# A change to a kernel

A Trainium2 kernel in Tile for eight cores. Each change is traced through the code before it is run; then its result is given, and at the end why.

## The inputs

From the reference program:

~~~python
D_MODEL = 1024
BATCH = 1
SEQ = 128
DEPTH = 1
DEC_BATCH = 1
DEC_SEQ = 1024
PAST_LEN = 128
GRID_W = 64
N_HEADS_A = 8
HEAD_K = 128
HEAD_V = 128
D_A = N_HEADS_A * HEAD_V
N_GROUPS_B = 4
GROUP_B = 128
D_B = N_GROUPS_B * GROUP_B
CHUNK = 32
EPS = 1e-6
SPLITS = (D_A, 2 * D_A, 3 * D_A, 4 * D_A, 5 * D_A, 5 * D_A + D_B, 5 * D_A + 2 * D_B,
          5 * D_A + 2 * D_B + D_MODEL)
D_IN = 5 * D_A + 2 * D_B + 2 * D_MODEL
kernel_name = "hgrn2_fnet_gated_diffusion_step"
_drawn_inputs = setup_float32
def setup_float32(seed: int = 0) -> dict:
    key = jax.random.key(0)
    ks = jax.random.split(key, 16)
    D = D_MODEL
    f32 = jnp.float32
    return {
        "x_prompt": jax.random.normal(ks[0], (BATCH, SEQ, D), f32),
        "x_sample": jax.random.normal(ks[1], (DEC_BATCH, DEC_SEQ, D), f32),
        "state_hgrn": 0.3 * jax.random.normal(ks[2], (DEC_BATCH, DEPTH, 2, N_HEADS_A, HEAD_K, HEAD_V), f32),
        "c": jax.random.normal(ks[3], (DEC_BATCH, D), f32),
        "c_ctx": jax.random.normal(ks[4], (D,), f32),
        "norm_w": 1.0 + 0.01 * jax.random.normal(ks[5], (DEPTH, D), f32),
        "w_ada": 0.5 * D ** -0.5 * jax.random.normal(ks[6], (DEPTH, D, 3 * D), f32),
        "b_ada": 0.02 * jax.random.normal(ks[7], (DEPTH, 3 * D), f32),
        "w_in": D ** -0.5 * jax.random.normal(ks[8], (DEPTH, D, D_IN), f32),
        "lb_raw": 0.5 * jax.random.normal(ks[9], (DEPTH, 2, D_A), f32),
        "gnorm_w": 1.0 + 0.01 * jax.random.normal(ks[10], (DEPTH, D_A), f32),
        "w_pa": D_A ** -0.5 * jax.random.normal(ks[11], (DEPTH, D_A, D), f32),
        "w_pb": D_B ** -0.5 * jax.random.normal(ks[12], (DEPTH, D_B, D), f32),
        "w_o": D ** -0.5 * jax.random.normal(ks[13], (DEPTH, D, D), f32),
        "final_norm_w": 1.0 + 0.01 * jax.random.normal(ks[14], (D,), f32),
    }
def setup_float32(seed=0):
    import zlib
    import numpy as np
    out = dict(_drawn_inputs(seed))
    spreads = {}
    factors = {'state_hgrn': 200.0, 'norm_w': 16.872, 'gnorm_w': 200.0, 'final_norm_w': 179.858}
    for name, (base, spread) in spreads.items():
        noise = np.random.default_rng([zlib.crc32(name.encode()), seed]).standard_normal(out[name].shape)
        drawn = base * np.exp(spread * noise) if base else spread * noise
        out[name] = __import__('jax').numpy.asarray(drawn.astype(out[name].dtype))
    for name, factor in factors.items():
        out[name] = (out[name] * factor).astype(out[name].dtype)
    return out
def setup_inputs():
    return {k: jnp.asarray(v).astype(jnp.bfloat16) for k, v in setup_float32(0).items()}
~~~

## The kernel

This version passes the check below. Lines that stand in the diff are not repeated here, as marked.

~~~python
import numpy as np
# ... lines 2 to 7 stand in the diff
AF = mybir.ActivationFunctionType
ALU = mybir.AluOpType
ALL = ("core_a", "core_b", "hbm")
EPS = 1e-6
T = 1152
NCH = 9
# ... lines 14 to 19 stand in the diff
        "gnorm_w": (None, ALL),
    }
def _tables():
    bf = ml_dtypes.bfloat16
    nf = 256
    freqs = 1.0 / (10000.0 ** (np.arange(nf, dtype=np.float64) / nf))
    def emb(n):
        a = np.arange(n, dtype=np.float64)[:, None] * freqs[None, :]
        return np.concatenate([np.sin(a), np.cos(a)], axis=-1).astype(bf)
    def dft(n, scale):
        j = np.arange(n)
        a = 2 * np.pi * ((j[:, None] * j[None, :]) % n) / n
        return (np.cos(a) * scale), (np.sin(a) * scale)
    cl, sl = dft(1024, 1 / 32.0)
    cp, sp = dft(128, 1 / np.sqrt(128.0))
    cc, sc = dft(128, 1 / np.sqrt(128.0))
    chan = np.concatenate(
        [cc.reshape(128, 2, 64), -sc.reshape(128, 2, 64)], axis=2
    ).transpose(1, 0, 2)
    s = np.arange(32)
    masks = np.zeros((6, 32, 32), np.uint8)
    masks[0] = np.eye(32)
    for i, m in enumerate((1, 2, 4, 8, 16)):
        same = (s[:, None] // (2 * m)) == (s[None, :] // (2 * m))
# ... lines 44 to 65 stand in the diff
    tab = {k: nc.inline_tensor(v, name="tab_" + k) for k, v in _tables().items()}
    y_prompt, y_sample, new_state = outs
    w_in = ins["w_in"]
    xs_d = ins["x_sample"]
    xp_d = ins["x_prompt"]
    from contextlib import ExitStack
    with ExitStack() as es:
        sb = es.enter_context(tc.sbuf_pool(name="sb", bufs=1))
# ... lines 74 to 154 stand in the diff
        nc.scalar.activation(csig[:], pc[:], AF.Sigmoid)
        csil = sb.tile([128, 8, 2], BF, name="csil")
        nc.vector.tensor_mul(
            csil[:].rearrange("p k v -> p v k"), csig[:].rearrange("p (v k) -> p v k", v=2), pc[:].rearrange("p (v k) -> p v k", v=2)
        )
        pm = bank([2, 384])
        for k in range(8):
            nc.tensor.matmul(pm[:], csil[:, k, :], wada[:, k, :], start=k == 0, stop=k == 7)
        mrow = sb.tile([2, 384], F32, name="mrow")
        nc.vector.tensor_add(mrow[:], pm[:], bada[:])
        mall = sb.tile([16, 384], F32, name="mall")
        with tc.collective(replica_groups=GROUPS, shared_outs=[mall[:]], sems=1) as cc:
            inc = cc.remote_dma_broadcast_einops(mall[:], mrow[:], remote_sem=cc.sems[0], repeat="R p c -> S (R p) c")
            cc.wait_inc(cc.sems[0], inc, acquire=[mall[:]])
        pmt = bank([128, 3, 16])
        for j in range(3):
            nc.tensor.transpose(pmt[:, j, :], mall[:, j * 128 : j * 128 + 128], identf[:])
        modt = sb.tile([128, 2, 24], F32, name="modt")
        for v in range(2):
            nc.vector.tensor_copy(
                modt[:, v, :].rearrange("p (r j) -> p j r", j=3), pmt[:].rearrange("p j (r v) -> p j r v", v=2)[:, :, :, v]
            )
        amul = sb.tile([128, 2, 8], F32, name="amul")
        for v in range(2):
# ... lines 179 to 224 stand in the diff
        qp_b = sb.tile([128, T], BF, name="qp_b")
        ksum = sb.tile([128, T], BF, name="ksum")
        za = sb.tile([128, T], BF, name="za")
# ... lines 228 to 296 stand in the diff
            kb_l, kb_r = lr(ks_b)
            if m <= 16:
                qc = wk.tile([128, T], BF, name="qc")
                kc = wk.tile([128, T], BF, name="kc")
                qc_l, qc_r = lr(qc)
                kc_l, kc_r = lr(kc)
                nc.vector.tensor_copy(qc_r, qf_r)
                nc.gpsimd.tensor_copy(qc_l, qb_l)
                nc.vector.tensor_copy(kc_l, kf_l)
                nc.scalar.copy(kc_r, kb_r)
                diag_level(li + 1, kc, qc)
            elif m == 32:
# ... lines 309 to 320 stand in the diff
            else:
# ... lines 322 to 337 stand in the diff
                        eng(
# ... lines 339 to 364 stand in the diff
                for n in range(nn):
                    nc.tensor.transpose(p[:, n, :], kk[:, (c0 + n) * 128 : (c0 + n) * 128 + 128], ident[:])
                nc.scalar.copy(kt[:, c0 : c0 + nn, :], p[:, 0:nn, :])
        stb = sb.tile([128, 2, 8, 128], BF, name="stb")
        stf = [s0[:, 0, :], s0[:, 1, :]]
# ... lines 370 to 376 stand in the diff
                n = st if d == 0 else 7 - st
# ... lines 378 to 433 stand in the diff
            p = bank([128, 512])
            for n in range(t0 // 128, (t0 + nn) // 128):
                o = p[:, n * 128 - t0 : n * 128 - t0 + 128]
                nc.tensor.matmul(o, vt[:, n, :], attf[:, n, :], start=True, stop=n == 8)
# ... lines 438 to 487 stand in the diff
            for d in range(nd):
                c0 = (d0 + d) * 128
                for k in range(8):
                    nc.tensor.matmul(po[:, d, :], wo[:, k, c0 : c0 + 128], mg[:, k, :], start=k == 0, stop=k == 7)
                q = d0 + d
                nc.vector.scalar_tensor_tensor(
                    z[:, q, 0:128], po[:, d, 0:128], modt[:, 0, 16 + q : 17 + q], xot[:, q, 0:128], op0=ALU.mult, op1=ALU.add
                )
                nc.vector.scalar_tensor_tensor(
                    z[:, q, 128:144], po[:, d, 128:144], modt[:, 1, 16 + q : 17 + q], xot[:, q, 128:144], op0=ALU.mult, op1=ALU.add
                )
        ys = cpool.tile([128, 1024], BF, name="ys")
        yp = cpool.tile([16, 1024], BF, name="yp")
        for (y, lo, n) in ((ys, 0, 128), (yp, 128, 16)):
            p = bank([128, 1024], BF)
            for k in range(8):
                nc.tensor.transpose(p[0:n, k * 128 : k * 128 + 128], z[:, k, lo : lo + n], ident[:])
            junk = wk.tile([128, 1024], BF, name="junk")
            s2 = wk.tile([128, 1], F32, name="s2")
            nc.scalar.activation(junk[0:n, :], p[0:n, :], AF.Square, accum_out=s2[0:n, :])
            s3 = wk.tile([128, 1], F32, name="s3")
            nc.vector.tensor_scalar(s3[0:n, :], s2[0:n, :], 1.0 / 1024, EPS, op0=ALU.mult, op1=ALU.add)
            nc.gpsimd.tensor_tensor(s3[0:n, :], s3[0:n, :], nhalf[0:n, 0:1], op=ALU.pow)
            nc.vector.scalar_tensor_tensor(y[:], p[0:n, :], s3[0:n, :], fnw[0:n, :], op0=ALU.mult, op1=ALU.mult)
        ysall = wpa
        ypall = wo[0:16]
        with tc.collective(replica_groups=GROUPS, shared_outs=[ysall[:], ypall], sems=2) as cc:
            i1 = cc.remote_dma_broadcast_einops(ysall[:], ys[:], remote_sem=cc.sems[0], repeat="R p f -> S p R f")
            i2 = cc.remote_dma_broadcast_einops(ypall, yp[:], remote_sem=cc.sems[1], repeat="R p f -> S p R f")
            cc.wait_inc(cc.sems[0], i1, acquire=[ysall[:]])
            cc.wait_inc(cc.sems[1], i2, acquire=[ypall])
        nc.sync.dma_start(out=y_sample[0].rearrange("(r p) f -> p r f", p=128), in_=ysall[:])
        nc.scalar.dma_start(out=y_prompt[0].rearrange("(r p) f -> p r f", p=16), in_=ypall)
~~~

## The check

Each version is built for the chip and then run in the instruction-level simulator with its race detector on. The run must end, and the outputs must be finite and agree with the reference within bounds. A version can fail by a data race, a semaphore race, a deadlock, NaN or inf, wrong values, a read of memory that it has not written, or a refusal by the build. The simulator fills memory that was never written with NaN and refuses most reads of bytes that still belong to an earlier tile. Tile gives a tile its slot at its first write; tiles of one tag take their slots in the order in which the code first writes them, while other ready work may be reordered; a deadlock over slots is found when the kernel is built. The race detector takes semaphore waits and drains, with what follows from them, as order. Queue order serves between TensorE's matmuls and transposes, except in the row-tile case below; on another engine it does not order a compute instruction's write after an earlier compute instruction's read, whatever the distance. It also counts as data races, when nothing orders them, two engines on one PSUM bank and 32-partition quadrant, reads included; two matmuls from different row tiles of one tiling mode into one bank and quadrant; and two Pool instructions in which different Q7 cores both read or both write the same 16 partitions, the cores being counted from each operand's start partition. A wait on an engine's compute instruction covers its earlier compute instructions. Most reads of SBUF or PSUM bytes last written under another tensor's name are refused, padding included.

## Change 1, to the kernel above

~~~diff
--- before.py
+++ after.py
@@ -2,6 +2,8 @@
 import ml_dtypes
 import concourse.bass as bass
 from concourse import mybir
+from concourse.libnrt import PhysicalAddress
+from concourse.replica_groups import get_dma_mask_from_physical, logical_to_physical_core_id
 BF = mybir.dt.bfloat16
 F32 = mybir.dt.float32
 U8 = mybir.dt.uint8
@@ -14,6 +16,7 @@
 GROUPS = [list(range(8))]
 def input_shard_spec():
     return {
+        "x_sample": (None, ALL, None),
         "w_ada": (None, None, ALL),
         "b_ada": (None, ALL),
         "state_hgrn": (None, None, None, ALL, None, None),
@@ -44,22 +47,50 @@
         diff = (s[:, None] // m) != (s[None, :] // m)
         masks[i + 1] = same & diff
     masks = np.tile(masks.transpose(1, 0, 2), (4, 1, 1))
-    sel = np.zeros((16, 16, 128), np.float32)
-    for r in range(16):
-        sel[r, r, :] = 1.0
+    chan = np.stack([np.concatenate([chan[e][64 * (1 - e) : 64 * (2 - e)], chan[e][64 * e : 64 * e + 64]]) for e in range(2)])
     fl = np.zeros((1024, 1040))
     fl[:, 0:513] = cl[:, 0:513]
     fl[:, 520:1032] = sl[:, 0:512]
     return {
         "posr": emb(16),
-        "posc": emb(64),
+        "posc": np.tile(emb(64), (2, 1)),
         "fl": fl.astype(bf),
         "cp": np.concatenate([cp, sp], axis=1).astype(bf),
         "chan": np.ascontiguousarray(chan).astype(bf),
         "masks": np.ascontiguousarray(masks),
+        "perm": np.eye(128)[:, [32 * (p % 4) + p // 4 for p in range(128)]].astype(bf),
         "ident": np.eye(128).astype(bf),
         "identf": np.eye(16).astype(np.float32),
     }
+def _arms(tc):
+    for arm in tc.SwitchCoreId([mybir.EngineType.Pool], n=128):
+        me = arm.logical % 8
+        phys = [logical_to_physical_core_id(arm.logical - me + r, arm.node_id_4, trn_type="TRN2") for r in range(8)]
+        yield me, [PhysicalAddress.from_phys(p) for p in phys], [get_dma_mask_from_physical(arm.pa.phys, p) for p in phys]
+def split_engines(me, legal):
+    free = 0xFFFF
+    masks = {}
+    for r in sorted(range(8), key=lambda r: (bin(legal[r]).count("1"), (r - me) % 8)):
+        got = [1 << e for e in range(16) if legal[r] & free & (1 << e)][:2]
+        assert len(got) == 2
+        masks[r] = sum(got)
+        free &= ~masks[r]
+    return masks
+def exchange(tc, cc, sem, pieces):
+    for me, pa, legal in _arms(tc):
+        masks = split_engines(me, legal)
+        cc.remote_dma_fused(
+            [
+                bass.RemoteDMATransfer(
+                    dma_engine_mask=masks[r],
+                    pieces=[
+                        ([bass.Src(src)], [bass.Dst(dst, rid=pa[r].rid, pnc=pa[r].pnc, write_sem=sem.sem)])
+                        for src, dst in pieces(me, r)
+                    ],
+                )
+                for r in range(8)
+            ]
+        )
 def kernel(tc, ins, outs):
     nc = tc.nc
     pid = nc.partition_id()
@@ -74,81 +105,95 @@
         wk = es.enter_context(tc.sbuf_pool(name="wk", bufs=2))
         pa_cm = tc.sbuf_pool(name="pa", bufs=1)
         ap_ = pa_cm.__enter__()
-        ps = es.enter_context(tc.psum_pool(name="ps", bufs=8))
-        def bank(shape, dt=F32):
-            return ps.tile(shape, dt, tag="b", name="bank")
-        ident = sb.tile([128, 128], BF, name="ident")
-        nc.scalar.dma_start(out=ident[:], in_=tab["ident"][:, :])
-        identf = sb.tile([16, 16], F32, name="identf")
-        nc.scalar.dma_start(out=identf[:], in_=tab["identf"][:, :])
+        px_cm = tc.sbuf_pool(name="px", bufs=1)
+        px = px_cm.__enter__()
+        ps = es.enter_context(tc.psum_pool(name="ps", bufs=4))
+        def bank(shape, dt=F32, tag="s"):
+            return ps.tile(shape, dt, tag=tag, name="bank")
+        xt = sb.tile([128, 1024], BF, name="xt")
+        nc.sync.dma_start(out=xt[:], in_=xs_d[0])
         cvec = sb.tile([16, 128], BF, name="cvec")
         nc.scalar.dma_start(out=cvec[0:8, :], in_=ins["c"][0, :].rearrange("(k p) -> k p", p=128))
         nc.scalar.dma_start(out=cvec[8:16, :], in_=ins["c_ctx"][:].rearrange("(k p) -> k p", p=128))
-        wada = ap_.tile([128, 8, 384], BF, name="wada")
-        nc.scalar.dma_start(out=wada[:], in_=ins["w_ada"][0].rearrange("(k p) m -> p k m", p=128))
-        bada = sb.tile([2, 384], BF, name="bada")
-        for v in range(2):
-            nc.scalar.dma_start(out=bada[v : v + 1, :], in_=ins["b_ada"][:, :])
+        ident = sb.tile([128, 128], BF, name="ident")
+        nc.scalar.dma_start(out=ident[:], in_=tab["ident"][:, :])
         posc = sb.tile([128, 512], BF, name="posc")
-        posr = ap_.tile([128, 8, 512], BF, name="posr")
+        nc.sync.dma_start(out=posc[:], in_=tab["posc"][:, :])
+        wada = px.tile([128, 8, 384], BF, name="wada")
+        nc.sync.dma_start(out=wada[:], in_=ins["w_ada"][0].rearrange("(k p) m -> p k m", p=128))
+        rown = px.tile([128, 512], BF, name="rown")
         for h in range(2):
-            nc.sync.dma_start(out=posc[h * 64 : h * 64 + 64, :], in_=tab["posc"][:, :])
-            nc.sync.dma_start(
-                out=posr[h * 64 : h * 64 + 64, :, :],
-                in_=tab["posr"][:, :].rearrange("(i h) f -> h i f", h=2)[h : h + 1].broadcast_to([64, 8, 512]),
-            )
-        xt = ap_.tile([128, 9, 1024], BF, name="xt")
-        for i in range(8):
-            nc.sync.dma_start(out=xt[:, i, :], in_=xs_d[0, i * 128 : i * 128 + 128, :])
-        nc.sync.dma_start(out=xt[:, 8, :], in_=xp_d[0])
-        def wseg(col, n, name):
-            t = ap_.tile([128, 8, n], BF, name=name)
-            nc.sync.dma_start(out=t[:], in_=w_in[0, :, bass.ds(col, n)].rearrange("(k p) c -> p k c", p=128))
-            return t
-        w_q = wseg(pid * 128, 128, "w_q")
-        w_ff = wseg(pid * 128 + 1024, 128, "w_ff")
-        w_fb = wseg(pid * 128 + 2048, 128, "w_fb")
-        w_v = wseg(pid * 128 + 3072, 128, "w_v")
-        w_za = wseg(pid * 128 + 4096, 128, "w_za")
-        w_u = wseg((pid // 2) * 128 + 5120, 128, "w_u")
-        w_zb = wseg(pid * 64 + 5632, 64, "w_zb")
-        w_ga = wseg(pid * 128 + 6144, 128, "w_ga")
-        w_gb = wseg(pid * 128 + 7168, 128, "w_gb")
-        def col128(src, n, name, dt=BF):
-            t = sb.tile([128, n], dt, name=name)
-            nc.scalar.dma_start(out=t[:], in_=src.rearrange("(k p) -> p k", p=128))
-            return t
-        nw_b = col128(ins["norm_w"][0, :], 8, "nw_b")
-        gn_b = sb.tile([128, 1], BF, name="gn_b")
-        nc.scalar.dma_start(out=gn_b[:], in_=ins["gnorm_w"][0, :].unsqueeze(1))
-        s0 = sb.tile([128, 2, 128], BF, name="s0")
-        nc.scalar.dma_start(out=s0[:], in_=ins["state_hgrn"][0, 0, :, 0].rearrange("d c v -> c d v"))
-        masks = sb.tile([128, 6, 32], U8, name="masks")
-        nc.scalar.dma_start(out=masks[:], in_=tab["masks"][:, :, :])
-        chan = sb.tile([128, 128], BF, name="chan")
-        nc.scalar.dma_start(out=chan[:], in_=tab["chan"][bass.ds(pid % 2, 1), :, :].rearrange("a p c -> p (a c)"))
-        cp = sb.tile([128, 256], BF, name="cp")
-        nc.scalar.dma_start(out=cp[:], in_=tab["cp"][:, :])
-        xown = sb.tile([128, 1024], BF, name="xown")
-        nc.scalar.dma_start(out=xown[:], in_=xs_d[0, bass.ds(pid * 128, 128), :])
-        xpown = sb.tile([16, 1024], BF, name="xpown")
-        nc.scalar.dma_start(out=xpown[:], in_=xp_d[0, bass.ds(pid * 16, 16), :])
-        rown = sb.tile([128, 512], BF, name="rown")
-        for h in range(2):
-            nc.scalar.dma_start(
+            nc.gpsimd.dma_start(
                 out=rown[h * 64 : h * 64 + 64, :],
                 in_=tab["posr"][bass.ds(pid * 2 + h, 1), :].broadcast_to([64, 512]),
             )
-        fl = ap_.tile([128, 8, 1040], BF, name="fl")
-        nc.sync.dma_start(out=fl[:], in_=tab["fl"][:, :].rearrange("(k p) c -> p k c", p=128))
-        fnw = sb.tile([128, 1024], BF, name="fnw")
-        nc.scalar.dma_start(out=fnw[:], in_=ins["final_norm_w"][:].unsqueeze(0).broadcast_to([128, 1024]))
+        xp = px.tile([128, 1024], BF, name="xp")
+        nc.sync.dma_start(out=xp[:], in_=xp_d[0])
+        bada = sb.tile([2, 384], BF, name="bada")
+        nc.scalar.dma_start(out=bada[:], in_=ins["b_ada"][:, :].broadcast_to([2, 384]))
+        identf = sb.tile([16, 16], F32, name="identf")
+        nc.scalar.dma_start(out=identf[:], in_=tab["identf"][:, :])
+        nw_b = sb.tile([128, 8], BF, name="nw_b")
+        nc.scalar.dma_start(out=nw_b[:], in_=ins["norm_w"][0, :].rearrange("(k p) -> p k", p=128))
+        def wseg(segs, name):
+            t = ap_.tile([128, 8, 128], BF, name=name)
+            c0 = 0
+            for col, n in segs:
+                nc.sync.dma_start(
+                    out=t[:, :, c0 : c0 + n], in_=w_in[0, :, bass.ds(col, n)].rearrange("(k p) c -> p k c", p=128)
+                )
+                c0 += n
+            return t
+        w_ff = wseg([(pid * 128 + 1024, 128)], "w_ff")
+        w_fb = wseg([(pid * 128 + 2048, 128)], "w_fb")
+        w_q = wseg([(pid * 128, 128)], "w_q")
+        w_uz = wseg([(pid * 64 + 5632, 64), (pid * 64 + 5120, 64)], "w_uz")
+        w_v = wseg([(pid * 128 + 3072, 128)], "w_v")
+        masks = sb.tile([128, 6, 32], U8, name="masks")
+        nc.sync.dma_start(out=masks[:], in_=tab["masks"][:, :, :])
+        perm = sb.tile([128, 128], BF, name="perm")
+        nc.sync.dma_start(out=perm[:], in_=tab["perm"][:, :])
+        w_ga = wseg([(pid * 128 + 6144, 128)], "w_ga")
+        w_gb = wseg([(pid * 128 + 7168, 128)], "w_gb")
+        chan = sb.tile([128, 128], BF, name="chan")
+        nc.sync.dma_start(out=chan[:], in_=tab["chan"][bass.ds(pid % 2, 1), :, :].rearrange("a p c -> p (a c)"))
+        cp = sb.tile([128, 256], BF, name="cp")
+        nc.sync.dma_start(out=cp[:], in_=tab["cp"][:, :])
+        w_za = wseg([(pid * 128 + 4096, 128)], "w_za")
+        s0 = sb.tile([128, 2, 128], BF, name="s0")
+        nc.sync.dma_start(out=s0[:], in_=ins["state_hgrn"][0, 0, :, 0].rearrange("d c v -> c d v"))
+        gn_b = sb.tile([128, 1], BF, name="gn_b")
+        nc.sync.dma_start(out=gn_b[:], in_=ins["gnorm_w"][0, :].unsqueeze(1))
+        wpb = sb.tile([128, 4, 1024], BF, name="wpb")
+        nc.sync.dma_start(out=wpb[:], in_=ins["w_pb"][0].rearrange("(k p) c -> p k c", p=128))
+        wpa = sb.tile([128, 8, 1024], BF, name="wpa")
+        nc.sync.dma_start(out=wpa[:], in_=ins["w_pa"][0].rearrange("(k p) c -> p k c", p=128))
         nhalf = sb.tile([128, 9], F32, name="nhalf")
         nc.vector.memset(nhalf[:], -0.5)
         onesm = sb.tile([128, 128], BF, name="onesm")
         nc.vector.memset(onesm[:], 1.0 / 128.0)
         epsc = sb.tile([128, 1], F32, name="epsc")
         nc.vector.memset(epsc[:], EPS)
+        def normed(x, name):
+            junk = wk.tile([128, 1024], BF, name="junk")
+            ss = sb.tile([128, 1], F32, name="ss_" + name)
+            nc.scalar.activation(junk[:], x[:], AF.Square, accum_out=ss[:])
+            rstd = sb.tile([128, 1], F32, name="rstd_" + name)
+            nc.vector.tensor_scalar(rstd[:], ss[:], 1.0 / 1024, EPS, op0=ALU.mult, op1=ALU.add)
+            nc.gpsimd.tensor_tensor(rstd[:], rstd[:], nhalf[:, 0:1], op=ALU.pow)
+            xn = wk.tile([128, 1024], BF, name="xn")
+            nc.vector.tensor_scalar(xn[:], x[:], rstd[:], None, op0=ALU.mult)
+            pt = bank([128, 8, 128], BF)
+            for k in range(8):
+                nc.tensor.transpose(pt[:, k, :], xn[:, k * 128 : k * 128 + 128], ident[:])
+            return pt
+        nc.vector.tensor_add(xt[:, 512:1024], xt[:, 512:1024], posc[:])
+        nc.vector.tensor_add(xt[:, 0:512], xt[:, 0:512], rown[:])
+        pt = normed(xt, "s")
+        xg = px.tile([128, 8, 128], BF, name="xg")
+        nc.vector.tensor_copy(xg[:, 0:4], pt[:, 0:4])
+        nc.scalar.copy(xg[:, 4:8], pt[:, 4:8])
+        xall = px.tile([128, 8, 8, 128], BF, name="xall")
         pc = bank([128, 16], BF)
         nc.tensor.transpose(pc[:], cvec[:], ident[0:16, 0:16])
         csig = sb.tile([128, 16], F32, name="csig")
@@ -179,46 +224,46 @@
             nc.vector.scalar_tensor_tensor(
                 amul[:, v, :], modt[:, v, 8:16], 1.0, nw_b[:], op0=ALU.add, op1=ALU.mult
             )
+        with tc.collective(replica_groups=GROUPS, shared_outs=[xall[:]], sems=1) as cc:
+            inc = cc.remote_dma_broadcast_einops(xall[:], xg[:], remote_sem=cc.sems[0], repeat="R p k t -> S p R k t")
+            cc.wait_inc(cc.sems[0], inc, acquire=[xall[:]])
         ht = sb.tile([128, 8, T], BF, name="ht")
-        ss = sb.tile([128, 9], F32, name="ss")
-        rstd = sb.tile([128, 9], F32, name="rstd")
-        xn = xt
-        def norm_tile(i):
-            if i < 8:
-                nc.vector.tensor_add(xt[:, i, 0:512], xt[:, i, 0:512], posr[:, i, :])
-                nc.vector.tensor_add(xt[:, i, 512:1024], xt[:, i, 512:1024], posc[:])
-            junk = wk.tile([128, 1024], BF, name="junk")
-            nc.scalar.activation(junk[:], xt[:, i, :], AF.Square, accum_out=ss[:, i : i + 1])
-            nc.vector.tensor_scalar(rstd[:, i : i + 1], ss[:, i : i + 1], 1.0 / 1024, EPS, op0=ALU.mult, op1=ALU.add)
-            nc.gpsimd.tensor_tensor(rstd[:, i : i + 1], rstd[:, i : i + 1], nhalf[:, 0:1], op=ALU.pow)
-            nc.vector.tensor_scalar(xn[:, i, :], xt[:, i, :], rstd[:, i : i + 1], None, op0=ALU.mult)
-        for g, tiles in enumerate(((0, 1, 2, 3), (4, 5, 6, 7), (8,))):
-            for i in tiles:
-                norm_tile(i)
-            v = 1 if g == 2 else 0
-            n = len(tiles) * 128
-            for k in range(8):
-                pt = bank([128, 512], BF)
-                for j, i in enumerate(tiles):
-                    nc.tensor.transpose(pt[:, j * 128 : j * 128 + 128], xn[:, i, k * 128 : k * 128 + 128], ident[:])
-                nc.vector.tensor_scalar(
-                    ht[:, k, tiles[0] * 128 : tiles[0] * 128 + n],
-                    pt[:, 0:n],
-                    amul[:, v, k : k + 1],
-                    modt[:, v, k : k + 1],
-                    op0=ALU.mult,
-                    op1=ALU.add,
-                )
+        pp = normed(xp, "p")
+        for k in range(8):
+            nc.vector.tensor_scalar(
+                ht[:, k, 1024:1152], pp[:, k, :], amul[:, 1, k : k + 1], modt[:, 1, k : k + 1], op0=ALU.mult, op1=ALU.add
+            )
+        for k in range(8):
+            nc.vector.tensor_scalar(
+                ht[:, k, 0:1024].rearrange("p (r t) -> p r t", t=128),
+                xall[:, :, k, :],
+                amul[:, 0, k : k + 1],
+                modt[:, 0, k : k + 1],
+                op0=ALU.mult,
+                op1=ALU.add,
+            )
+        px_cm.__exit__(None, None, None)
+        pf_cm = tc.sbuf_pool(name="pf", bufs=1, reuse_waits="tile")
+        pf = pf_cm.__enter__()
+        fl = pf.tile([128, 8, 1040], BF, name="fl")
+        nc.sync.dma_start(out=fl[:], in_=tab["fl"][:, :].rearrange("(k p) c -> p k c", p=128))
         spans = ((0, 512), (512, 512), (1024, 128))
-        def proj(w, m, evac):
+        def proj(w, evac, perm=False):
             for t0, n in spans:
-                p = bank([128, 512])
+                p = bank([128, 512], tag="p")
                 for k in range(8):
-                    nc.tensor.matmul(p[0:m, 0:n], w[:, k, :], ht[:, k, t0 : t0 + n], start=k == 0, stop=k == 7)
-                evac(p[0:m, 0:n], t0, n)
+                    r = ht[:, k, t0 : t0 + n]
+                    o = p[:, 0:n]
+                    if perm:
+                        r = r.rearrange("p (c j s) -> p c s j", j=4, s=32)
+                        o = o.rearrange("p (c s j) -> p c s j", j=4, s=32)
+                    nc.tensor.matmul(o, w[:, k, :], r, start=k == 0, stop=k == 7)
+                evac(p[:, 0:n], t0, n)
         qs = sb.tile([128, T], BF, name="qs")
         f_f = sb.tile([128, T], F32, name="f_f")
         f_b = sb.tile([128, T], F32, name="f_b")
+        g_f = sb.tile([128, T], BF, name="g_f")
+        g_b = sb.tile([128, T], BF, name="g_b")
         ks_f = sb.tile([128, T], BF, name="ks_f")
         ks_b = sb.tile([128, T], BF, name="ks_b")
         qp_f = sb.tile([128, T], BF, name="qp_f")
@@ -228,69 +273,119 @@
         zb = sb.tile([64, T], BF, name="zb")
         ut = sb.tile([128, T], BF, name="ut")
         vt = sb.tile([128, 9, 128], BF, name="vt")
-        a2a = sb.tile([128, 8, 4, 144], BF, name="a2a")
-        nc.gpsimd.memset(a2a[64:128, :, 3, :], 0.0)
-        def a2a_view(comp, t0, n, m=128):
+        vtp = sb.tile([128, 9, 128], BF, name="vtp")
+        ya = sb.tile([128, 8, 144], BF, name="ya")
+        yb = sb.tile([64, 8, 144], BF, name="yb")
+        gates = sb.tile([128, 8, 2, 144], BF, name="gates")
+        def by_token_owner(t, t0, n):
             if t0 >= 1024:
-                return a2a[0:m, :, comp, 128:144]
+                return t[:, :, 128:144]
             s = t0 // 128
-            return a2a[0:m, s : s + n // 128, comp, 0:128]
+            return t[:, s : s + n // 128, 0:128]
         def as3(ap, t0):
             return ap.rearrange("p (s t) -> p s t", t=16 if t0 >= 1024 else 128)
         def silu_evac(dst):
             def f(p, t0, n):
-                m = p.shape[0]
                 sg = wk.tile([128, 512], BF, name="sg")
-                nc.scalar.activation(sg[0:m, 0:n], p, AF.Sigmoid)
-                nc.vector.tensor_mul(dst[0:m, t0 : t0 + n], sg[0:m, 0:n], p)
+                nc.scalar.activation(sg[:, 0:n], p, AF.Sigmoid)
+                nc.vector.tensor_mul(dst[:, t0 : t0 + n], sg[:, 0:n], p)
             return f
-        def forget_evac(f_, k_):
+        def forget_evac(f_, g_, k_):
             def f(p, t0, n):
                 nc.scalar.activation(f_[:, t0 : t0 + n], p, AF.Sigmoid)
                 nc.scalar.activation(k_[:, t0 : t0 + n], p, AF.Sigmoid, scale=-1.0)
+                nc.gpsimd.tensor_copy(g_[:, t0 : t0 + n], f_[:, t0 : t0 + n])
             return f
         def gate_evac(comp):
             def f(p, t0, n):
-                nc.scalar.activation(a2a_view(comp, t0, n), as3(p, t0), AF.Sigmoid)
+                nc.scalar.activation(by_token_owner(gates[:, :, comp, :], t0, n), as3(p, t0), AF.Sigmoid)
             return f
-        def copy_evac(dst):
-            def f(p, t0, n):
-                nc.vector.tensor_copy(dst[:, t0 : t0 + n], p)
-            return f
-        proj(w_q, 128, silu_evac(qs))
-        proj(w_ff, 128, forget_evac(f_f, ks_f))
-        proj(w_fb, 128, forget_evac(f_b, ks_b))
-        for c0 in (0, 4, 8):
-            n = min(4, 9 - c0)
-            p = bank([128, 4, 128])
-            for j in range(n):
-                for k in range(8):
-                    nc.tensor.matmul(
-                        p[:, j, :], ht[:, k, (c0 + j) * 128 : (c0 + j) * 128 + 128], w_v[:, k, :], start=k == 0, stop=k == 7
+        def uz_evac(p, t0, n):
+            nc.scalar.copy(ut[64:128, t0 : t0 + n], p[64:128])
+            sg = wk.tile([128, 512], BF, name="sg")
+            nc.scalar.activation(sg[0:64, 0:n], p[0:64], AF.Sigmoid)
+            nc.vector.tensor_mul(zb[:, t0 : t0 + n], sg[0:64, 0:n], p[0:64])
+        proj(w_ff, forget_evac(f_f, g_f, ks_f), True)
+        proj(w_fb, forget_evac(f_b, g_b, ks_b), True)
+        proj(w_q, silu_evac(qs), True)
+        proj(w_uz, uz_evac)
+        with tc.collective(replica_groups=GROUPS, shared_outs=[ut[0:64]], sems=1) as cc:
+            for me, pa, legal in _arms(tc):
+                def to(r, mask, *src_dst):
+                    return bass.RemoteDMATransfer(
+                        dma_engine_mask=mask,
+                        srcs=[bass.Src(a) for a in src_dst[:1]],
+                        dsts=[bass.Dst(src_dst[1] if src_dst else None, rid=pa[r].rid, pnc=pa[r].pnc, write_sem=cc.sems[0].sem)],
                     )
-            nc.scalar.copy(vt[:, c0 : c0 + n, :], p[:, 0:n, :])
-        nc.vector.tensor_mul(qp_f[:], qs[:], f_f[:])
-        nc.vector.tensor_mul(qp_b[:], qs[:], f_b[:])
+                cc.remote_dma_fused([to(me ^ 1, legal[me ^ 1], ut[64:128], ut[0:64])])
+                engines = split_engines(me, legal)
+                cc.remote_dma_fused([to(r, engines[r]) for r in range(8) if r != me ^ 1])
+            cc.wait_inc(cc.sems[0], 30, acquire=[ut[0:64]])
+        def proj_v():
+            for c0 in (0, 4, 8):
+                n = min(4, 9 - c0)
+                p = bank([128, 4, 128], tag="p")
+                for j in range(n):
+                    for k in range(8):
+                        nc.tensor.matmul(
+                            p[:, j, :], ht[:, k, (c0 + j) * 128 : (c0 + j) * 128 + 128], w_v[:, k, :], start=k == 0, stop=k == 7
+                        )
+                nc.scalar.copy(vt[:, c0 : c0 + n, :], p[:, 0:n, :])
+                p = bank([128, 4, 128], tag="p")
+                nc.tensor.matmul(p[:, 0:n, :], perm[:], vt[:, c0 : c0 + n, :], start=True, stop=True)
+                nc.scalar.copy(vtp[:, c0 : c0 + n, :], p[:, 0:n, :])
+        nc.vector.tensor_mul(qp_f[:], qs[:], g_f[:])
+        nc.vector.tensor_mul(qp_b[:], qs[:], g_b[:])
         nc.vector.tensor_add(ksum[:], ks_f[:], ks_b[:])
         attd = sb.tile([128, 9, 32], BF, name="attd")
         attf = sb.tile([128, 9, 128], BF, name="attf")
         nc.gpsimd.memset(attd[:], 0.0)
+        def blk(t, n, j):
+            return t[:, n * 128 : n * 128 + 128].rearrange("p (s j) -> p j s", j=4)[:, j, :]
+        def half(t, n, j):
+            return t[:, n * 128 : n * 128 + 128].rearrange("p (s j) -> p j s", j=4)[:, 2 * j : 2 * j + 2, :]
+        def chunk(t, n):
+            return t[:, n * 128 : n * 128 + 128].rearrange("p (s j) -> p j s", j=4)
         def diag_level(idx, kk, qq):
             p = bank([128, 9, 32])
             for n in range(NCH):
                 for j in range(4):
-                    t0 = n * 128 + j * 32
-                    nc.tensor.matmul(
-                        p[j * 32 : j * 32 + 32, n, :], kk[:, t0 : t0 + 32], qq[:, t0 : t0 + 32], start=True, stop=True
-                    )
+                    nc.tensor.matmul(p[j * 32 : j * 32 + 32, n, :], blk(kk, n, j), blk(qq, n, j), start=True, stop=True)
             nc.vector.copy_predicated(attd[:], masks[:, idx, :].unsqueeze(1).broadcast_to([128, 9, 32]), p[:])
+        fill = [proj_v, lambda: proj(w_ga, gate_evac(0)), lambda: proj(w_gb, gate_evac(1))]
         diag_level(0, ksum, qs)
         tot_f, tot_b = f_f, f_b
+        tob_f, tob_b = g_f, g_b
         for li, m in enumerate((1, 2, 4, 8, 16, 32, 64)):
             nb = T // (2 * m)
-            def lr(t):
-                v = t[:].rearrange("p (b h m) -> p b h m", h=2, m=m)
-                return v[:, :, 0, :], v[:, :, 1, :]
+            if m <= 16:
+                nbh = 16 // m
+                def lr(t):
+                    v = t[:].rearrange("p (b h i j) -> p h b i j", h=2, i=m, j=4)
+                    return v[:, 0], v[:, 1]
+                def tv(t):
+                    v = t[:].rearrange("p (b h j) -> p h b j", h=2, j=4)
+                    return v[:, 0], v[:, 1]
+                def bc(a):
+                    return a.unsqueeze(2).broadcast_to([128, 9 * nbh, m, 4])
+            elif m == 32:
+                def lr(t):
+                    v = t[:].rearrange("p (n s c h) -> p h n s c", h=2, c=2, s=32)
+                    return v[:, 0], v[:, 1]
+                def tv(t):
+                    v = t[:].rearrange("p (n c h) -> p h n c", h=2, c=2)
+                    return v[:, 0], v[:, 1]
+                def bc(a):
+                    return a.unsqueeze(2).broadcast_to([128, 9, 32, 2])
+            else:
+                def lr(t):
+                    v = t[:].rearrange("p (n s h i) -> p h n s i", h=2, i=2, s=32)
+                    return v[:, 0], v[:, 1]
+                def tv(t):
+                    v = t[:].rearrange("p (n h) -> p h n", h=2)
+                    return v[:, 0], v[:, 1]
+                def bc(a):
+                    return a.unsqueeze(2).unsqueeze(3).broadcast_to([128, 9, 32, 2])
             qf_l, qf_r = lr(qp_f)
             qb_l, qb_r = lr(qp_b)
             kf_l, kf_r = lr(ks_f)
@@ -309,12 +404,8 @@
                 p32 = bank([128, 9, 32])
                 for n in range(NCH):
                     for j in range(4):
-                        s0_ = n * 128 + j * 32
-                        t0 = n * 128 + (j ^ 1) * 32
                         kk, qq = (ks_f, qp_f) if j % 2 == 0 else (ks_b, qp_b)
-                        nc.tensor.matmul(
-                            p32[j * 32 : j * 32 + 32, n, :], kk[:, s0_ : s0_ + 32], qq[:, t0 : t0 + 32], start=True, stop=True
-                        )
+                        nc.tensor.matmul(p32[j * 32 : j * 32 + 32, n, :], blk(kk, n, j), blk(qq, n, j ^ 1), start=True, stop=True)
                 for j in range(4):
                     eng = nc.scalar.copy if j % 2 else nc.vector.tensor_copy
                     eng(attf[j * 32 : j * 32 + 32, :, (j ^ 1) * 32 : (j ^ 1) * 32 + 32], p32[j * 32 : j * 32 + 32])
@@ -322,16 +413,10 @@
                 for n0, nn in ((0, 8), (8, 1)):
                     p64 = bank([128, 8, 64])
                     for n in range(n0, n0 + nn):
-                        for j in range(2):
-                            s0_ = n * 128 + j * 64
-                            t0 = n * 128 + (j ^ 1) * 64
-                            kk, qq = (ks_f, qp_f) if j == 0 else (ks_b, qp_b)
+                        for j in range(4):
+                            kk, qq = (ks_f, qp_f) if j < 2 else (ks_b, qp_b)
                             nc.tensor.matmul(
-                                p64[j * 64 : j * 64 + 64, n - n0, :],
-                                kk[:, s0_ : s0_ + 64],
-                                qq[:, t0 : t0 + 64],
-                                start=True,
-                                stop=True,
+                                p64[j * 32 : j * 32 + 32, n - n0, :], blk(kk, n, j), half(qq, n, 1 - j // 2), start=True, stop=True
                             )
                     for j in range(2):
                         eng = nc.scalar.copy if j % 2 else nc.vector.tensor_copy
@@ -339,26 +424,80 @@
                             attf[j * 64 : j * 64 + 64, n0 : n0 + nn, (j ^ 1) * 64 : (j ^ 1) * 64 + 64],
                             p64[j * 64 : j * 64 + 64, 0:nn],
                         )
-            def tv(t):
-                v = t[:].rearrange("p (b h) -> p b h", h=2)
-                return v[:, :, 0], v[:, :, 1]
             tf_l, tf_r = tv(tot_f)
             tb_l, tb_r = tv(tot_b)
-            def bc(a):
-                return a.unsqueeze(2).broadcast_to([128, nb, m])
-            nc.vector.tensor_mul(qf_r, qf_r, bc(tf_l))
-            nc.vector.tensor_mul(qb_l, qb_l, bc(tb_r))
-            nc.vector.tensor_mul(kf_l, kf_l, bc(tf_r))
-            nc.vector.tensor_mul(kb_r, kb_r, bc(tb_l))
+            hf_l, hf_r = tv(tob_f)
+            hb_l, hb_r = tv(tob_b)
+            nc.vector.tensor_mul(qf_r, qf_r, bc(hf_l))
+            nc.vector.tensor_mul(qb_l, qb_l, bc(hb_r))
+            nc.vector.tensor_mul(kf_l, kf_l, bc(hf_r))
+            nc.vector.tensor_mul(kb_r, kb_r, bc(hb_l))
             ntf = sb.tile([128, nb], F32, name=f"totf{m}")
             ntb = sb.tile([128, nb], F32, name=f"totb{m}")
-            nc.vector.tensor_mul(ntf[:], tf_l, tf_r)
-            nc.vector.tensor_mul(ntb[:], tb_l, tb_r)
+            nsh = lambda t: t[:] if m == 64 else t[:].rearrange("p (b j) -> p b j", j=4 if m <= 16 else 2)
+            nc.gpsimd.tensor_mul(nsh(ntf), tf_l, tf_r)
+            nc.gpsimd.tensor_mul(nsh(ntb), tb_l, tb_r)
             tot_f, tot_b = ntf, ntb
+            if m < 64:
+                tob_f = sb.tile([128, nb], BF, name=f"tobf{m}")
+                tob_b = sb.tile([128, nb], BF, name=f"tobb{m}")
+                nc.scalar.copy(tob_f[:], ntf[:])
+                nc.scalar.copy(tob_b[:], ntb[:])
+            if fill and m in (1, 4, 16):
+                fill.pop(0)()
         for j in range(4):
             nc.gpsimd.tensor_copy(attf[j * 32 : j * 32 + 32, :, j * 32 : j * 32 + 32], attd[j * 32 : j * 32 + 32])
-        kt_f = sb.tile([128, 9, 128], BF, name="kt_f")
-        kt_b = sb.tile([128, 9, 128], BF, name="kt_b")
+        uc = qs[:].rearrange("p (n c) -> p n c", c=128)
+        for c0 in (0, 4, 8):
+            n = min(4, 9 - c0)
+            p = bank([128, 4, 128], tag="p")
+            for j in range(n):
+                nc.tensor.matmul(p[:, j, :], ut[:, (c0 + j) * 128 : (c0 + j) * 128 + 128], chan[:], start=True, stop=True)
+            nc.vector.tensor_copy(uc[:, c0 : c0 + n, :], p[:, 0:n, :])
+        pe_ = bank([64, 512], tag="p")
+        po_ = bank([64, 512], tag="p")
+        p5 = bank([64, 129], tag="p")
+        for i in range(8):
+            st, sp = i == 0, i == 7
+            nc.tensor.matmul(pe_[:], uc[:, i, 0:64], fl[:, i, 0:512], start=st, stop=sp)
+            nc.tensor.matmul(po_[:], uc[:, i, 64:128], fl[:, i, 520:1032], start=st, stop=sp)
+            nc.tensor.matmul(p5[:, 128:129], uc[:, i, 0:64], fl[:, i, 512:513], start=st, stop=sp)
+        nc.tensor.matmul(p5[:, 0:128], uc[:, 8, 0:64], cp[:, 0:128], start=True, stop=False)
+        nc.tensor.matmul(p5[:, 0:128], uc[:, 8, 64:128], cp[:, 128:256], start=False, stop=True)
+        osb = pf.tile([64, 512], F32, name="osb")
+        nc.scalar.copy(osb[:], po_[:])
+        yf = ksum[0:64]
+        nc.vector.tensor_add(yf[:, 0:512], pe_[:], osb[:])
+        nc.vector.tensor_sub(yf[:, 513:1024], pe_[:, 511:0:-1], osb[:, 511:0:-1])
+        nc.scalar.copy(yf[:, 512:513], p5[:, 128:129])
+        nc.scalar.copy(yf[:, 1024:1152], p5[:, 0:128])
+        for t0, n in ((0, 1024), (1024, 128)):
+            nc.vector.tensor_mul(by_token_owner(yb, t0, n), as3(zb[:, t0 : t0 + n], t0), as3(yf[:, t0 : t0 + n], t0))
+        rcg = sb.tile([128, 8, 2, 144], BF, name="rcg")
+        rcb = sb.tile([128, 4, 144], BF, name="rcb")
+        with tc.collective(replica_groups=GROUPS, shared_outs=[rcg[:], rcb[:]], sems=1) as cc:
+            exchange(
+                tc,
+                cc,
+                cc.sems[0],
+                lambda me, r: [
+                    (gates[:, r], rcg[:, me]),
+                    (yb[:, r], rcb[64 * (me % 2) : 64 * (me % 2) + 64, me // 2]),
+                ],
+            )
+            cc.wait_inc(cc.sems[0], 32, acquire=[rcg[:], rcb[:]])
+        proj(w_za, silu_evac(za))
+        pf_cm.__exit__(None, None, None)
+        pa_cm.__exit__(None, None, None)
+        cpool = es.enter_context(tc.sbuf_pool(name="pc", bufs=1, reuse_waits="tile"))
+        wo = cpool.tile([128, 8, 1024], BF, name="wo")
+        nc.sync.dma_start(out=wo[:], in_=ins["w_o"][0].rearrange("(k p) c -> p k c", p=128))
+        xpown = cpool.tile([16, 1024], BF, name="xpown")
+        nc.sync.dma_start(out=xpown[:], in_=xp_d[0, bass.ds(pid * 16, 16), :])
+        fnw = cpool.tile([128, 1024], BF, name="fnw")
+        nc.sync.dma_start(out=fnw[:], in_=ins["final_norm_w"][:].unsqueeze(0).broadcast_to([128, 1024]))
+        kt_f = g_f[:].rearrange("p (n c) -> p n c", c=128)
+        kt_b = g_b[:].rearrange("p (n c) -> p n c", c=128)
         for kk, kt in ((ks_f, kt_f), (ks_b, kt_b)):
             for c0, nn in ((0, 8), (8, 1)):
                 p = bank([128, 8, 128], BF)
@@ -370,7 +509,7 @@
         newst = sb.tile([128, 2, 128], BF, name="newst")
         for d, kt in enumerate((kt_f, kt_b)):
             p = bank([128, 128])
-            nc.tensor.matmul(p[:], kt[:, 8, :], vt[:, 8, :], start=True, stop=True)
+            nc.tensor.matmul(p[:], kt[:, 8, :], vtp[:, 8, :], start=True, stop=True)
             nc.scalar.copy(newst[:, d, :], p[:])
         for st in range(7):
             for d, kt in enumerate((kt_f, kt_b)):
@@ -378,56 +517,11 @@
                 nxt = n + 1 if d == 0 else n - 1
                 tot = tot_f if d == 0 else tot_b
                 p = bank([128, 128])
-                nc.tensor.matmul(p[:], kt[:, n, :], vt[:, n, :], start=True, stop=True)
+                nc.tensor.matmul(p[:], kt[:, n, :], vtp[:, n, :], start=True, stop=True)
                 cur = wk.tile([128, 128], F32, name=f"st{d}")
                 nc.vector.scalar_tensor_tensor(cur[:], stf[d], tot[:, n : n + 1], p[:], op0=ALU.mult, op1=ALU.add)
                 nc.gpsimd.tensor_copy(stb[:, d, nxt, :], cur[:])
                 stf[d] = cur[:]
-        stall = sb.tile([128, 8, 2, 128], BF, name="stall")
-        with tc.collective(replica_groups=GROUPS, shared_outs=[stall[:]], sems=1) as cc:
-            inc = cc.remote_dma_broadcast_einops(stall[:], newst[:], remote_sem=cc.sems[0], repeat="R p d v -> S p R d v")
-            cc.wait_inc(cc.sems[0], inc, acquire=[stall[:]])
-        for d in range(2):
-            nc.sync.dma_start(out=new_state[0, 0, d].rearrange("h c v -> c h v"), in_=stall[:, :, d, :])
-        proj(w_za, 128, silu_evac(za))
-        proj(w_u, 128, copy_evac(ut))
-        proj(w_zb, 64, silu_evac(zb))
-        proj(w_ga, 128, gate_evac(1))
-        proj(w_gb, 128, gate_evac(2))
-        uc = sb.tile([128, 9, 128], BF, name="uc")
-        for c0 in (0, 4, 8):
-            n = min(4, 9 - c0)
-            p = bank([128, 4, 128])
-            for j in range(n):
-                nc.tensor.matmul(p[:, j, :], ut[:, (c0 + j) * 128 : (c0 + j) * 128 + 128], chan[:], start=True, stop=True)
-            nc.vector.tensor_copy(uc[:, c0 : c0 + n, :], p[:, 0:n, :])
-        pe_ = bank([64, 512])
-        po_ = bank([64, 512])
-        p5 = bank([64, 129])
-        for i in range(8):
-            st, sp = i == 0, i == 7
-            nc.tensor.matmul(pe_[:], uc[:, i, 0:64], fl[:, i, 0:512], start=st, stop=sp)
-            nc.tensor.matmul(po_[:], uc[:, i, 64:128], fl[:, i, 520:1032], start=st, stop=sp)
-            nc.tensor.matmul(p5[:, 128:129], uc[:, i, 0:64], fl[:, i, 512:513], start=st, stop=sp)
-        nc.tensor.matmul(p5[:, 0:128], uc[:, 8, 0:64], cp[:, 0:128], start=True, stop=False)
-        nc.tensor.matmul(p5[:, 0:128], uc[:, 8, 64:128], cp[:, 128:256], start=False, stop=True)
-        osb = ap_.tile([64, 512], F32, name="osb")
-        nc.scalar.copy(osb[:], po_[:])
-        yf = sb.tile([64, T], BF, name="yf")
-        nc.vector.tensor_add(yf[:, 0:512], pe_[:], osb[:])
-        nc.vector.tensor_sub(yf[:, 513:1024], pe_[:, 511:0:-1], osb[:, 511:0:-1])
-        nc.scalar.copy(yf[:, 512:513], p5[:, 128:129])
-        nc.scalar.copy(yf[:, 1024:1152], p5[:, 0:128])
-        for t0, n in ((0, 1024), (1024, 128)):
-            nc.vector.tensor_mul(a2a_view(3, t0, n, 64), as3(zb[:, t0 : t0 + n], t0), as3(yf[:, t0 : t0 + n], t0))
-        pa_cm.__exit__(None, None, None)
-        cpool = es.enter_context(tc.sbuf_pool(name="pc", bufs=1, reuse_waits="tile"))
-        wpa = cpool.tile([128, 8, 1024], BF, name="wpa")
-        nc.sync.dma_start(out=wpa[:], in_=ins["w_pa"][0].rearrange("(k p) c -> p k c", p=128))
-        wpb = cpool.tile([64, 8, 1024], BF, name="wpb")
-        nc.sync.dma_start(out=wpb[:], in_=ins["w_pb"][0].rearrange("(k p) c -> p k c", p=64))
-        wo = cpool.tile([128, 8, 1024], BF, name="wo")
-        nc.sync.dma_start(out=wo[:], in_=ins["w_o"][0].rearrange("(k p) c -> p k c", p=128))
         gn = sb.tile([128, 1], F32, name="gn")
         nc.vector.tensor_copy(gn[:], gn_b[:])
         for t0, nn in spans:
@@ -438,50 +532,57 @@
                 if n < 8:
                     sf = s0[:, 0, :] if n == 0 else stb[:, 0, n, :]
                     sbw = s0[:, 1, :] if n == 7 else stb[:, 1, n, :]
-                    nc.tensor.matmul(o, sf, qp_f[:, n * 128 : n * 128 + 128], start=False, stop=False)
-                    nc.tensor.matmul(o, sbw, qp_b[:, n * 128 : n * 128 + 128], start=False, stop=True)
-            sq = wk.tile([128, 512], BF, name="sq")
+                    nc.tensor.matmul(o, sf, chunk(qp_f, n), start=False, stop=False)
+                    nc.tensor.matmul(o, sbw, chunk(qp_b, n), start=False, stop=True)
+            sq = wk.tile([128, 512], BF, name="sg")
             nc.scalar.activation(sq[:, 0:nn], p[:, 0:nn], AF.Square)
             pq = bank([128, 512])
             nc.tensor.matmul(pq[:, 0:nn], onesm[:], sq[:, 0:nn], start=True, stop=True)
             r1 = wk.tile([128, 512], F32, name="r1")
             nc.scalar.activation(r1[:, 0:nn], pq[:, 0:nn], AF.Ln, bias=epsc[:])
-            r2 = wk.tile([128, 512], F32, name="r2")
+            r2 = r1
             nc.scalar.activation(r2[:, 0:nn], r1[:, 0:nn], AF.Exp, scale=-0.5)
             o1 = wk.tile([128, 512], BF, name="o1")
             nc.vector.scalar_tensor_tensor(o1[:, 0:nn], p[:, 0:nn], gn[:], r2[:, 0:nn], op0=ALU.mult, op1=ALU.mult)
-            nc.vector.tensor_mul(a2a_view(0, t0, nn), as3(o1[:, 0:nn], t0), as3(za[:, t0 : t0 + nn], t0))
-        rc = cpool.tile([128, 8, 4, 144], BF, name="rc")
-        with tc.collective(replica_groups=GROUPS, shared_outs=[rc[:]], sems=1) as cc:
-            inc = cc.remote_dma_broadcast_einops(rc[:], a2a[:], remote_sem=cc.sems[0], rearrange="R p S c t -> S p R c t")
-            cc.wait_inc(cc.sems[0], inc, acquire=[rc[:]])
-        nc.vector.tensor_add(xown[:, 0:512], xown[:, 0:512], rown[:])
-        nc.vector.tensor_add(xown[:, 512:1024], xown[:, 512:1024], posc[:])
+            nc.vector.tensor_mul(by_token_owner(ya, t0, nn), as3(o1[:, 0:nn], t0), as3(za[:, t0 : t0 + nn], t0))
         xot = cpool.tile([128, 8, 144], BF, name="xot")
         p = bank([128, 8, 128], BF)
         for k in range(8):
-            nc.tensor.transpose(p[:, k, :], xown[:, k * 128 : k * 128 + 128], ident[:])
+            nc.tensor.transpose(p[:, k, :], xt[:, k * 128 : k * 128 + 128], ident[:])
         nc.scalar.copy(xot[:, :, 0:128], p[:])
         p = bank([128, 8, 16], BF)
         for k in range(8):
             nc.tensor.transpose(p[:, k, :], xpown[:, k * 128 : k * 128 + 128], ident[0:16, 0:16])
         nc.scalar.copy(xot[:, :, 128:144], p[:])
+        rca = sb.tile([128, 8, 144], BF, name="rca")
+        with tc.collective(replica_groups=GROUPS, shared_outs=[rca[:]], sems=1) as cc:
+            exchange(tc, cc, cc.sems[0], lambda me, r: [(ya[:, r], rca[:, me])])
+            cc.wait_inc(cc.sems[0], 16, acquire=[rca[:]])
+        stall = sb.tile([128, 8, 2, 128], BF, name="stall")
+        with tc.collective(replica_groups=GROUPS, shared_outs=[stall[:]], sems=1) as cc:
+            inc = cc.remote_dma_broadcast_einops(stall[:], newst[:], remote_sem=cc.sems[0], repeat="R p d v -> S p R d v")
+            cc.wait_inc(cc.sems[0], inc, acquire=[stall[:]])
+        for d in range(2):
+            nc.sync.dma_start(out=new_state[0, 0, d].rearrange("h c v -> c h v"), in_=stall[:, :, d, :])
         mg = cpool.tile([128, 8, 144], BF, name="mg")
+        m2 = cpool.tile([128, 8, 144], BF, name="m2")
         batches = ((0, 3), (3, 3), (6, 2))
         for d0, nd in batches:
+            pb = bank([128, 3, 144], tag="p")
+            for d in range(nd):
+                c0 = (d0 + d) * 128
+                for k in range(4):
+                    nc.tensor.matmul(pb[:, d, :], wpb[:, k, c0 : c0 + 128], rcb[:, k, :], start=k == 0, stop=k == 3)
+            nc.vector.tensor_mul(m2[:, d0 : d0 + nd], rcg[:, d0 : d0 + nd, 1, :], pb[:, 0:nd])
+        for d0, nd in batches:
             pa = bank([128, 3, 144])
-            pb = bank([128, 3, 144])
             for d in range(nd):
                 c0 = (d0 + d) * 128
                 for k in range(8):
-                    nc.tensor.matmul(pa[:, d, :], wpa[:, k, c0 : c0 + 128], rc[:, k, 0, :], start=k == 0, stop=k == 7)
-                for k in range(8):
-                    nc.tensor.matmul(pb[:, d, :], wpb[:, k, c0 : c0 + 128], rc[0:64, k, 3, :], start=k == 0, stop=k == 7)
+                    nc.tensor.matmul(pa[:, d, :], wpa[:, k, c0 : c0 + 128], rca[:, k, :], start=k == 0, stop=k == 7)
             m1 = wk.tile([128, 3, 144], BF, name="m1")
-            m2 = wk.tile([128, 3, 144], BF, name="m2")
-            nc.vector.tensor_mul(m1[:, 0:nd], rc[:, d0 : d0 + nd, 1, :], pa[:, 0:nd])
-            nc.vector.tensor_mul(m2[:, 0:nd], rc[:, d0 : d0 + nd, 2, :], pb[:, 0:nd])
-            nc.vector.tensor_add(mg[:, d0 : d0 + nd, :], m1[:, 0:nd], m2[:, 0:nd])
+            nc.vector.tensor_mul(m1[:, 0:nd], rcg[:, d0 : d0 + nd, 0, :], pa[:, 0:nd])
+            nc.vector.tensor_add(mg[:, d0 : d0 + nd, :], m1[:, 0:nd], m2[:, d0 : d0 + nd])
         z = cpool.tile([128, 8, 144], BF, name="z")
         for d0, nd in batches:
             po = bank([128, 3, 144])
~~~

### Trace

1. Hunks in order.
- Imports, and a shard of `x_sample` over its token axis.
- Tables: `posc` doubled, `chan` rows reordered, `perm` added, `sel` dropped. New helpers: `_arms`, `split_engines`, `exchange`.
- Pools: `px` added; PSUM becomes 4 slots in each of tags `s` and `p`. Loads are reordered, `w_u`/`w_zb` merge into `w_uz`, and `wpa`/`wpb` move to `sb`.
- Norm: each core norms its own 128 tokens and broadcasts `xg` into `xall`. `px` closes and `pf` opens for `fl`.
- Projections write a permuted token layout for q and f. Half of `ut` comes from a pair exchange.
- Scan levels use position `4*s+j`, with bf16 totals `tob`.
- FFT part moves earlier, `uc` lives in `qs`, `yf` in `ksum`, `kt` in `g_f`/`g_b`.
- The single all-to-all becomes two exchanges: `rcg`/`rcb` and `rca`. The tail reads these.

2. SBUF space, rounded to 32 bytes per tile. Does it fit?
- `sb` loads, constants and norm scalars: 31264. `csig` to `amul`: 3424, giving 34688. `ht` 18432: 53120. `qs`, f, g, ks, qp: 25344, giving 78464.
- `ksum`, `za`, `zb`, `ut`, `vt`, `vtp`, `ya`, `yb`: 18432, giving 96896. `gates` 4608, `attd`+`attf` 2880: 104384.
- Totals `totf*`/`totb*`: 2 x 4640, giving 113664. `tob*`: 2 x 2336, giving 118336.
- `rcg`+`rcb` 5760, `stb`+`newst` 4608, `gn` 32, `rca`+`stall` 6400: 135136.
- `wk`: junk 2048, xn 2048, sg 1024, qc and kc 4608, st0/st1 1024, r1 2048, o1 1024, m1 864, s2/s3 64 = 14752, doubled 29504: 164640.
- `pa`: eight weights of 2048 = 16384: 181024. `px`: 6144+1024+2048+2048+16384 = 27648: 208672.
- The Trainium skill's SBUF page gives about 208 KiB usable. The slack is about 4200. `pf` needs 16640+2048, less than `px`. `cpool` needs 16384+2048+2048+4x2304+2x2048 = 33792, less than `pa`+`px`. It fits.

3. PSUM: two tags of four one-bank slots make eight banks. The most held at once in `p` is `pe_`, `po_`, `p5`, three of four. In `proj_v` the first `p` is evacuated to `vt` before the second tile's matmul reads `vt`. In the output loop `p` and `pq` hold two `s` slots. No slot cycle appears.

4. Input identity: `xs_d[0]` is now [128,1024], the core's own tokens. `rown` takes rows `pid*2+h`, the same row that tile `i=pid` formerly took. `xt` halves receive `rown` in 0:512 and `posc` in 512:1024. Then `xall[p,R,k,t]` lands in `ht[:,k,R*128+t]`. Token order is kept, and the prompt fills 1024:1152.

5. Does `proj(..., True)` permute correctly? Input column `c*128+32*j+s` goes to output position `c*128+4*s+j`: `r` reads `(c j s)` as `c s j`, and `o` is contiguous in `c s j`. For span 512 c is 4, for 128 it is 1. `blk(t,n,j)` reads `s j -> j s` at j, which restores tokens 32j..32j+31. `perm[k,p]` is 1 at `k=32*(p%4)+p//4`, so `vtp` row p is the token of position p, matching `kt` rows. `chunk` yields j-major, s-minor, the natural order for `o`. All agree.

6. Levels by hand. m=1: `nbh`=16, b=144, `(b h i j)`=144*2*1*4=1152; `tv(f_f)` gives [144,4]; `ntf` has 576 = 144*4. m=16: `nbh`=1, b=9; totals of 72 split to 9x2x4, and `ntf` has 36. m=32: 36 = (9,c=2,h=2), with h=j%2, result 18 = 9x2. m=64: 18 = (9,h=2), result 9, read as `tot[:, n:n+1]`. `tob` is made for m<64 and read next level; the first `tob` is `g_f`. The broadcast operands have three free dims such as [9*nbh,m,4], and the vector page's tensor-tensor layout has three 3-D patterns with the partition count apart.

7. m=32 and m=64 products. j=0: keys block 0, queries block 1, written to `attf[0:32,:,32:64]`. m=64, j=1: keys block 1, `half(qq,n,1)` selects j 2..3, giving 64 columns at partitions 32:64; j=3 uses `half(...,0)` with `ks_b`. Output is column tiles over full K=128 rows, so no two row tiles share a bank. The copies take `j*64`, both quadrants filled. Together with the diagonal copies every `attf` block is written.

8. Pair exchange: `w_uz` puts z at output rows 0:64 and u at 64:128; `uz_evac` reads each at its own partitions. The peer's `ut[64:128]` arrives in `ut[0:64]`. `chan[e]` puts rows `64*(1-e)..` first, the peer's channels, then its own. It matches.

9. Count 30: does it agree? `exchange` with one piece waits 16 = 8 senders x 2 engines; with two pieces, 32. In the pair exchange seven senders on two engines give 14, and the peer's transfer must give 16, so `legal[me ^ 1]` needs all sixteen engines. A pair shares an SEngine, but the mask function's body is not printed. The exact sum 14+16 fits, and every core including itself signals, so no earlier value can pass the wait. Split masks are disjoint by `free &= ~masks[r]`.

10. Exchange shapes: `gates[:, r]` is [128,2,144] into `rcg[:, me]`; `yb[:, r]` is [64,144] into `rcb[64*(me%2).., me//2]`. With me=5 that is rows 64:128 of k=2, channels 320..383, which `w_pb` as `(k p)` expects. The eight senders cover all of `rcb`. Tail: comp 0 is ga with `pa`, comp 1 is gb with `pb`.

11. Reused bytes. `uc` overwrites `qs` after its last reader, `diag_level(0, ksum, qs)` and the `qp` products. `yf` overwrites `ksum` after the same level. `kt_f` overwrites `g_f` after level 1. All are tracked under the same tile. Could `fl` overwrite `xg` while the broadcast still reads it? The send is an instruction reading `xg`, so the release of the tile depends on it; how the sends' completion is counted is not in the printed lines. Sources `gates`, `yb`, `ya`, `ut` are never rewritten.

12. Engine legality: the new Pool operations `g_` copy and totals product read and write SBUF only, from partition 0, so every core keeps its own 16 partitions. `xn`, `pt` and `pp` are transposes of bf16 into bf16 banks of 2 KiB. `r2 = r1` is an in-place activation with an identical pattern. `sq` shares tag `sg` in shape and dtype.

13. Precision: the factors `tob` are rounded once per level from float32 totals `ntf`, so no rounding compounds through the totals themselves; q and k were already bf16 products. `tot` for the state stays float32.

14. Pool nesting: `px` exits before `pf` enters, `pf` exits before `pa`. `ysall = wpa` keeps shape [128,8,1024] in `sb`, and its last reads precede the final collective by data.

15. Weighing: no certain fault was found. The riskiest new access is the peers' write into `ut[0:64]`, closed by `cc.wait_inc(cc.sems[0], 30, acquire=[ut[0:64]])`; the reuse of `xg` by `fl` is next. The forecast is a pass.

Verdict before the run: it passes the check (chance of passing: 77 in 100).

### Result

The version deadlocked.

~~~text
concourse.bass_interp.DeadlockException: Deadlock detected!
 Core 5 deadlocked waiting for Sem104 (collective_3_88), sem=16 is_ge 32 in instruction I-4607
 Core 5 deadlocked waiting for Sem104 (collective_3_88), sem=16 is_ge 32 in instruction I-4612
~~~

## Trying a fix

Core 5 holds 16 on Sem104 and waits for 32. The name `collective_3_88` likely counts collectives from 0: `mall`, `xall`, `ut[0:64]`, then `rcg`/`rcb`; that one alone announces 32. In `exchange` each of eight senders makes one `RemoteDMATransfer` per receiver, on the two engines that `split_engines` gives it. The observed 16 is 8 x 2: a transfer likely signals once per engine after all its pieces, although each `Dst` names the semaphore. The change announced 8 x 2 x 2, counting `gates` and `yb` separately, and nothing sends the other 16. The repair must announce 16 for the two-piece transfer. Splitting it into two transfers would also change the sends, so the count is the smaller cure. The one-piece exchange into `rca` already announces 16, and no other printed call packs several pieces.

~~~diff
--- before.py
+++ after.py
@@ -486,5 +486,5 @@
                 ],
             )
-            cc.wait_inc(cc.sems[0], 32, acquire=[rcg[:], rcb[:]])
+            cc.wait_inc(cc.sems[0], 16, acquire=[rcg[:], rcb[:]])
         proj(w_za, silu_evac(za))
         pf_cm.__exit__(None, None, None)
~~~

With 16 announced, the readers of `rcg` and `rcb` start once all eight senders have signalled on both engines, which is the whole total reached. If a signal came after the first piece instead of the last, the reads of `rcb` would race. The tail after the exchange, the reuse of `wpa` and the reuse of `px` bytes by `fl` may hide a second fault. The exact 16 in the message makes a pass likely. Chance of passing: 84 in 100.

The patched version passed the check.

The pass confirms that 16 is the full count for the two-piece exchange; the patched version was not run on a chip. The patch cures the fault: no send or order changes, and readers of `rcg` and `rcb` still wait for the whole total. Nothing is given up. Splitting the pieces into two transfers is another place to mend, untested. The pass also covers the `wpa` and `fl` reuse that the forecast feared.

## Why change 1 failed

The rule that decides the case is that the increment belongs to an engine of a transfer, not to a piece. The message's 16 and the pass with 16 announced show it, and it agrees with the Trainium skill's DMA page, where each participating engine's last descriptor posts a strongly ordered +1 after that engine's earlier writes. Before the change, `remote_dma_broadcast_einops` returned `inc`, so no count was written by hand. A chip would hang too (not run): nothing else raises the semaphore, and the skill's page on hangs names unsatisfiable waits as a usual cause.

The trace in hindsight. Step 9 went wrong at "with two pieces, 32". It counted eight senders times two engines, then doubled for the pieces, which gave the code's own constant. No line or page was quoted for an increment per piece. In `exchange` the mask stands once per transfer, outside the `pieces` list, which was a reason to doubt the doubling. `write_sem` stands inside each piece, though, so the printed lines alone do not decide the count; the run does.

The same step also worked backward for the pair exchange, deriving sixteen engines in `legal[me ^ 1]` from the 30. There the 14 + 16 sum held, since the patched version passed with 30 unchanged. Step 15 then named the write that this wait closes the riskiest access and left the 32 unranked. Step 12 misnames `xn`, without effect on the result: it is an SBUF tile that the transposes read, and `pt` and `pp` are the banks that they write.

To carry over. When several copies are grouped as pieces of one remote transfer, count the semaphore's increments by adding up, over the senders, the engines in each sender's mask (senders times engines where all masks are of one size), independently of the announced constant, and do not multiply by the number of pieces.
